# A change to a kernel

A Trainium2 kernel in Tile. Each change is traced through the code before it is run; then its result is given, and at the end why.

## The inputs

From the reference program:

~~~python
D_MODEL = 1024
BATCH = 1
SEQ = 1024
DEPTH = 1
D_MIX = D_MODEL
HEAD_DIM = 64
D_ATTN = D_MIX // 2
N_Q_HEADS = D_ATTN // HEAD_DIM
N_KV_HEADS = 2
Q_PER_KV = N_Q_HEADS // N_KV_HEADS
WINDOW = 128
BLOCK = WINDOW
D_SSM = D_MIX - D_ATTN
SSM_GROUP = 16
N_SSM_GROUPS = D_SSM // SSM_GROUP
STATE = 64
D_KV = N_KV_HEADS * HEAD_DIM
D_IN = D_ATTN + 2 * D_KV + D_SSM
D_FF = ((8 * D_MODEL // 3 + 127) // 128) * 128
N_MOD = 9
EPS = 1e-6
kernel_name = "hybrid_swa_sinks_s5_macaron_sandwich_adaln"
~~~

The reference program's inputs, by name, type and shape:

~~~text
x: float32 [1, 1024, 1024]
c: float32 [1, 1024]
w_ada: float32 [1, 1024, 9216]
b_ada: float32 [1, 9216]
g_pre_ff1: float32 [1, 1024]
g_post_ff1: float32 [1, 1024]
w1_gate: float32 [1, 1024, 2816]
w1_up: float32 [1, 1024, 2816]
w1_down: float32 [1, 2816, 1024]
g_pre_mix: float32 [1, 1024]
g_post_mix: float32 [1, 1024]
w_in: float32 [1, 1024, 1280]
attn_sinks: float32 [1, 8]
ssm_a_re: float32 [1, 32, 64]
ssm_a_im: float32 [1, 32, 64]
ssm_log_step: float32 [1, 32]
ssm_b_re: float32 [1, 32, 64, 16]
ssm_b_im: float32 [1, 32, 64, 16]
ssm_c_re: float32 [1, 32, 16, 64]
ssm_c_im: float32 [1, 32, 16, 64]
ssm_d: float32 [1, 512]
ssm_w_glu: float32 [1, 512, 512]
ssm_b_glu: float32 [1, 512]
g_attn_out: float32 [1, 512]
g_ssm_out: float32 [1, 512]
w_out: float32 [1, 1024, 1024]
g_pre_ff2: float32 [1, 1024]
g_post_ff2: float32 [1, 1024]
w2_gate: float32 [1, 1024, 2816]
w2_up: float32 [1, 1024, 2816]
w2_down: float32 [1, 2816, 1024]
~~~

## The kernel

This version passes the check below. Parts that the changes do not touch are left out, as marked.

~~~python
from contextlib import ExitStack
import numpy as np
import concourse.bass as bass
import concourse.tile as tile
from concourse import mybir
from concourse.masks import make_identity
from concourse._compat import with_exitstack
F32 = mybir.dt.float32
F32R = mybir.dt.float32r
I32 = mybir.dt.int32
AF = mybir.ActivationFunctionType
ALU = mybir.AluOpType
MUL, ADD, SUB, MAX, MIN = ALU.mult, ALU.add, ALU.subtract, ALU.max, ALU.min
P = 128
D = 1024
NK = 8
NT = 8
FF = 2816
NF = FF // P
EPS = 1e-6
NH = 8
BIG = 12582912.0
NEG = -1.0e30
@with_exitstack
def tile_layer(ctx: ExitStack, tc: tile.TileContext, a: dict, out: bass.AP, stage: str = "all"):
    nc = tc.nc
    pe, act, dve, pool, sp = nc.tensor, nc.scalar, nc.vector, nc.gpsimd, nc.sync
    cp = ctx.enter_context(tc.tile_pool(name="consts", bufs=1))
    sb = ctx.enter_context(tc.tile_pool(name="slots", bufs=1))
    sm = ctx.enter_context(tc.tile_pool(name="small", bufs=4))
    ps = ctx.enter_context(tc.tile_pool(name="banks", bufs=1, space=bass.MemoryType.PSUM))
    dr = ctx.enter_context(tc.tile_pool(name="dram", bufs=1, space=bass.MemoryType.DRAM))
    uid = [0]
    def slot(tag, shape, dt=F32):
        uid[0] += 1
        return sb.tile([P] + list(shape), dt, tag=tag, name=f"{tag}_{uid[0]}")
    def bank(tag, shape=(512,)):
        uid[0] += 1
        return ps.tile([P] + list(shape), F32, tag=tag, name=f"{tag}_{uid[0]}")
    def small(n, name):
        uid[0] += 1
# ... lines 42 to 49 stand in the diff
    def names(c, *idx):
        return tuple(f"{c}{i}" for i in idx)
    def split(hi, lo, src, eng=dve):
        act.copy(hi, src)
        eng.tensor_tensor(lo, src, hi.bitcast(F32), op=SUB)
    def mm3(psum, wh, wl, xh, xl, first, last, goes_on=False):
        pe.matmul(psum, wh, xh, start=first, stop=False, skip_group_check=goes_on)
        pe.matmul(psum, wh, xl, start=False, stop=False, skip_group_check=goes_on)
        pe.matmul(psum, wl, xh, start=False, stop=last, skip_group_check=goes_on)
    last_of = {}
    def pinned(f, *args, hold=True):
        traced = nc.cur_bb.bb.instructions
        n = len(traced)
        r = f(*args)
        for i in list(traced[n:]):
            prev = last_of.get(i.engine)
            if prev is not None:
                tc.add_manual_dep(
                    i, prev.name, mybir.DependencyInfo(mybir.DependencyClass.NoSync, mybir.DependencyReason.DATA),
                    reason="pinned",
                )
            if hold:
                last_of[i.engine] = i
        return r
    tr_rot = Rot("b6", "b7")
    o_rot = Rot(*names("h", *range(8)))
    ident = cp.tile([P, P], F32, name="ident")
    make_identity(nc, ident)
    ones = cp.tile([P, 2], F32, name="ones")
# ... lines 79 to 81 left out
    gsc = cp.tile([P, 3, 8], F32, name="gsc")
    ggc = cp.tile([P, 3, 8], F32, name="ggc")
    r8 = cp.tile([P, 16], F32, name="r8")
    rstd_a, rstd_s, ss_a = (cp.tile([P, 8], F32, name=x) for x in ("rstd_a", "rstd_s", "ss_a"))
    sink = cp.tile([P, NH], F32, name="sink")
    rows = cp.tile([8, 3, P], F32, name="rows")
    def load_c(eng):
        crow = slot("c0", [D])
        tc.keep_in_program_order(eng.dma_start(crow, a["c"].partition_broadcast(P)))
        act.activation(crow, crow, AF.Silu)
        return crow
    crow1 = slot("a24", [D])[0:1]
    tc.keep_in_program_order(sp.dma_start(crow1, a["c"].rearrange("(a d) -> a d", a=1)))
    ones_row = slot("h7", [P])[0:1]
    pool.memset(ones_row, 1.0)
    crow = slot("c0", [D])
    b_ada = cols[:, 0:72]
    gains = cols[:, 72:120].rearrange("p (v k) -> p v k", v=6)
    g_attn, g_ssm, b_glu, d_col = (cols[:, 120 + 4 * i : 124 + 4 * i] for i in range(4))
    x_d = [a["x"], dr.tile([NT, P, D], F32, name="x1_d"), dr.tile([NT, P, D], F32, name="x2_d"), out]
    row_d = dr.tile([3, D], F32, name="row_d")
    e_d = dr.tile([4, P, 4, 2, P], F32, name="e_d")
    f_d = dr.tile([4, P, 2, 4, P], F32, name="f_d")
# ... lines 105 to 113 stand in the diff
        dve.scalar_tensor_tensor(y, s, 1.5, y, op0=ADD, op1=MUL)
        return y
    def rstd_of(ss, n, count):
        v = small(n, "rsv")
        dve.tensor_scalar(v, ss, 1.0 / count, EPS, op0=MUL, op1=ADD)
        return rsqrt(v, n)
    def row_rstd(src, junk):
        ss = small(1, "ss")
        act.activation(junk, src, AF.Square, accum_out=ss)
        return rstd_of(ss, 1, D)
# ... lines 124 to 132 left out
    def mod(v):
        return modc[:, 8 * v : 8 * v + 8]
# ... lines 135 to 140 left out
    def gate_store(n):
        pt = bank(tr_rot(), [P])
# ... lines 143 to 147 left out
    def load_row(n, tag):
        r = slot(tag, [D])
        sp.dma_start(r, row_d[n].partition_broadcast(P))
        return r
    def turned(xs, b, scale=None):
        pt = bank(tr_rot(), [4, P])
# ... lines 154 to 161 left out
    def to_hf(t, xs, hf, *ns, scale=None):
        for b, n in enumerate(ns):
            pt = turned(xs, b, scale)
            for kk in range(4):
                k = 4 * b + kk
                dst = hf[k][:, t * P : (t + 1) * P]
# ... lines 168 to 181 left out
    def to_mix(t, xs, stage, b, i):
        pt = turned(xs, b)
        for kk in range(4):
            k = 4 * b + kk
            dst, src = by_j(stage[k], 16 * i, 16), pt[:, kk, :].rearrange("p (j l) -> p j l", j=8)
            scale, shift = gsc[:, 1, k : k + 1], mod(3)[:, k : k + 1]
# ... lines 188 to 192 left out
        pt = bank(f"b{4 + k % 4}", [4, P])
# ... lines 194 to 196 left out
        dst = stage.rearrange("p (j t l) -> p t j l", j=8, t=4)
        src = pt.rearrange("p t (j l) -> p t j l", j=8)
        scale, shift = gsc[:, 1, k : k + 1], mod(3)[:, k : k + 1]
# ... lines 200 to 207 left out
    def epilogue(n, t, f, grow, x_tag, j_tag, g_tag, normed, eng=dve):
# ... lines 209 to 211 left out
        eng.tensor_tensor(g, f, grow, op=MUL)
# ... lines 213 to 217 left out
    def epilogue_four(n, f, grow, junks, x_tags, junk_tag, normed):
        halves = slice(0, 512), slice(512, D)
        ss = small(8, "ss4")
        X = {}
# ... lines 222 to 234 left out
        def add(t):
            dve.scalar_tensor_tensor(X[t], f[t], X["r"][:, t : t + 1], X[t], op0=MUL, op1=ADD)
            sp.dma_start(x_d[n + 1][t], X[t])
            if normed:
                act.activation(slot(junk_tag, [D]), X[t], AF.Square, accum_out=X["ss"][:, t : t + 1])
        def second_norm():
            X["r"] = rstd_of(X["ss"], 4, D)
        def scaled(t):
            act.activation(f[t], X[t], AF.Identity, scale=X["r"][:, t : t + 1])
# ... lines 244 to 248 left out
    def epilogue_half(n, t, f, grow, x_tag, j_tag, normed):
        xt, junk = slot(x_tag, [D]), slot(j_tag, [D])
        sp.dma_start(xt, x_d[n][t])
        halves = slice(0, 512), slice(512, D)
        ss = small(2, "ssh")
        lo, hi = halves
# ... lines 255 to 273 left out
    class Weights:
        ORDER = ("1", "5", "6", "2", "7", "3", "4")
        FIRST = ("1", "2", "5", "6", "7", "3", "4")
        def __init__(self, w, first_tags, eng):
            self.w, self.first_tags, self.eng = w, first_tags, eng
            self.seq = [(u, m) for m in self.FIRST for u in (2, 3)]
            self.seq += [(u, m) for u in range(4, NF) for m in self.ORDER]
            self.raw, self.state, self.ops, self.n = {}, {}, {}, 0
            self.src, self.summed = {}, set()
            self.r_rot = Rot(*names("r", 0, 1, 2, 3))
            self.w_rot = Rot(*names("w", 0, 1, 2, 3))
            self.t_rot = Rot("t0", "t1")
        def load(self, u, c):
            if u >= NF or (u, c) in self.raw:
                return
            r = slot(self.r_rot(), [2, 512])
            sp.dma_start(r, self.w[u // 2, u % 2, c])
            self.raw[u, c] = r
            self.state.setdefault(u, {})
        def load_halves(self, u, c, tags):
            self.raw[u, c] = [slot(t, [512]) for t in tags]
            for f, r in enumerate(self.raw[u, c]):
                sp.dma_start(r, self.w[u // 2, u % 2, c][:, f])
            self.state.setdefault(u, {})
        def first(self, c):
# ... lines 299 to 308 stand in the diff
            self.summed.add(n)
            u, m = self.seq[n]
            for i in range(2):
                self.load(u, i)
            r0, r1, st = self.raw[u, 0], self.raw[u, 1], self.state[u]
            b11, b12, b21, b22 = r0[:, 0], r0[:, 1], r1[:, 0], r1[:, 1]
            if m == "5":
                dve.tensor_tensor(b11, b12, b11, op=SUB)
            if m == "6":
                st["t2"] = slot(self.t_rot(), [512])
                dve.tensor_tensor(st["t2"], b22, b11, op=SUB)
            if m == "7":
                dve.tensor_tensor(b12, b22, b12, op=SUB)
            if m == "4":
                dve.tensor_tensor(st["t2"], b21, st["t2"], op=SUB)
            self.src[n] = {"1": b11, "6": st.get("t2"), "2": b21, "5": b11, "7": b12, "3": b22, "4": st.get("t2")}[m]
        def conv(self, upto):
            while self.n < min(upto, len(self.seq)):
                u, m = self.seq[self.n]
                self.sum(self.n)
                op = slot(self.w_rot(), [2, 512], F32R)
                split(op[:, 0], op[:, 1], self.src.pop(self.n))
                self.ops[u, m] = op
                self.n += 1
                if m == "4":
                    for i in range(2):
                        self.load(u + 2, i)
# ... lines 336 to 342 stand in the diff
        def q(self, r, c, k):
            return self.hf[4 * c + k][:, 512 * r : 512 * r + 512]
        def put(self, name, k, src):
            o = slot(self.slots[name][k], [2, 512], F32R)
            split(o[:, 0], o[:, 1], src, self.eng if name == "a12" and k % 2 else dve)
            self.A.setdefault(name, []).append(o)
        def block(self, r, c, k):
            self.put(f"a{r + 1}{c + 1}", k, self.q(r, c, k))
        def summed(self, name, ks, f):
            q = {"s1": lambda k: self.q(1, 1, k), "s2": lambda k: self.q(1, 1, k), "s3": lambda k: self.q(1, 0, k),
                 "s4": lambda k: self.q(0, 1, k)}[name]
            ops = []
            for k in ks:
                f(k)
                o = slot(self.slots[name][k], [2, 512], F32R)
                act.copy(o[:, 0], q(k))
                self.A.setdefault(name, []).append(o)
                ops.append((o, q(k)))
# ... lines 361 to 365 left out
        def s1(self, *ks):
            q = self.q
            self.summed("s1", ks, lambda k: dve.tensor_tensor(q(1, 1, k), q(1, 0, k), q(1, 1, k), op=ADD))
        def s2(self, *ks):
            q = self.q
            self.summed("s2", ks, lambda k: dve.tensor_tensor(q(1, 1, k), q(1, 1, k), q(0, 0, k), op=SUB))
        def s3(self, *ks):
            q = self.q
            self.summed("s3", ks, lambda k: dve.tensor_tensor(q(1, 0, k), q(0, 0, k), q(1, 0, k), op=SUB))
        def s4(self, *ks):
            q = self.q
            self.summed("s4", ks, lambda k: dve.tensor_tensor(q(0, 1, k), q(0, 1, k), q(1, 1, k), op=SUB))
        def s12(self):
            q = self.q
            for k in range(4):
                dve.tensor_tensor(q(1, 1, k), q(1, 0, k), q(1, 1, k), op=ADD)
                self.put("s1", k, q(1, 1, k))
                dve.tensor_tensor(q(1, 0, k), q(0, 0, k), q(1, 0, k), op=SUB)
            for k in range(4):
                dve.tensor_tensor(q(1, 1, k), q(1, 1, k), q(0, 0, k), op=SUB)
                self.put("s2", k, q(1, 1, k))
                dve.tensor_tensor(q(0, 1, k), q(0, 1, k), q(1, 1, k), op=SUB)
        def s34(self):
            for k in range(4):
                self.put("s3", k, self.q(1, 0, k))
            for k in range(4):
                self.put("s4", k, self.q(0, 1, k))
        def first_part(self, r, c, k, us):
            x = self.A[f"a{r + 1}{c + 1}"][k]
# ... lines 395 to 401 stand in the diff
            for k in range(4):
                self.first_part(r, c, k, (0, 1))
                if between:
                    between(k)
        def first_done(self, r):
            for f in range(2):
                s = slot(o_rot(), [512])
                act.activation(s, self.pb[r, 0, f], AF.Silu)
                dve.tensor_tensor(s, s, self.pb[r, 1, f], op=MUL)
# ... lines 411 to 475 stand in the diff
    BANK_OF = {"1": 0, "6": 0, "7": 0, "4": 0, "2": 4, "5": 4, "3": 4}
    def down(n, wd, then, hook, last):
        g_d = g_ds[n // 2]
        ns = len(PRODUCTS) * NH_F
        L, R, raw, ops, late_ops, last_raw, last_ops = {}, {}, {}, {}, {}, {}, {}
        raw_rots = [Rot(*names("a", 20, 21, 22, 23)), Rot(*names("a", 11, 12, 13, 14, 15, 27)), Rot(*names("h", *range(6)))]
        a_rot, w_rot, piece_rot = Rot(*names("r", 0, 1, 2, 3)), Rot(*names("w", 0, 1, 2, 3)), Rot("t0", "t1")
        last_rot = Rot("a27", "w0", "w1", "r1")
        t1s, pb = {}, {}
        pieces = [(t, c, min(4, NH_F - c)) for t in range(4) for c in range(0, NH_F, 4)]
        state = {"load": 0, "sum": 0, "conv": 0, "lload": 0, "lconv": 0}
        def upto(key, n_, most, f):
            while state[key] < min(n_, most):
                f(state[key])
                state[key] += 1
        def load(s):
# ... lines 492 to 505 left out
        def sums(s):
            m, i = PRODUCTS[s // NH_F], s % NH_F
            k = s - NH_F - LAG
            if 0 <= k < NH_F:
                dve.tensor_tensor(R[k][:, 0], R[k][:, 1], R[k][:, 0], op=SUB)
            if m == "6":
                dve.tensor_tensor(L[i][:, 0], L[i][:, 0], R[i][:, 0], op=ADD)
            elif m == "5":
                t1s[i] = slot(piece_rot(), [512])
                dve.tensor_tensor(t1s[i], R[i][:, 1], L[i][:, 0], op=SUB)
            elif m == "3":
                dve.tensor_tensor(L[i][:, 1], L[i][:, 1], L[i][:, 0], op=SUB)
        def conv(s):
            m, i = PRODUCTS[s // NH_F], s % NH_F
            upto("load", s + 1, ns, load)
            upto("sum", s + 1, ns, sums)
            src = t1s.pop(i) if m == "5" else {"1": L, "2": L, "6": L, "3": R, "7": R}[m][i][:, m in "23"]
            g = raw.pop(s)
            x, w = slot(a_rot(), [2, 512], F32R), slot(w_rot(), [2, 512], F32R)
            split(x[:, 0], x[:, 1], g)
            split(w[:, 0], w[:, 1], src)
            ops[s] = (x, w)
            upto("load", s + 7 if s > 3 else s + 5, ns, load)
# ... lines 529 to 541 left out
        lo, hi = slice(0, 512), slice(512, D)
        on_first, on_both = epilogue_four(
            n, f, lambda: grow, Rot("h6", "h7"), names("a", 11, 12, 13, 14), "a15", then is not None)
        for s in range(ns):
# ... lines 546 to 551 left out
            pbs = pb[BANK_OF[m]]
            for t in range(4):
                tk = slice(t * P, (t + 1) * P)
# ... lines 555 to 567 left out
            if s == 2 * NH_F:
                grow = load_row(n, "c0")
# ... lines 570 to 611 left out
    mb = Rot(*names("b", *range(8)))
    class Stream:
        def __init__(self, items, r_rot, ahead):
            self.items, self.r_rot, self.ahead = items, r_rot, ahead
            self.raw, self.ready, self.i = {}, {}, 0
        def load(self, upto):
            while self.i < min(upto, len(self.items)):
                ap, shape = self.items[self.i][:2]
                r = slot(self.r_rot(), shape)
                sp.dma_start(r, ap)
                self.raw[self.i] = r
                self.i += 1
        def conv(self, i):
            if i >= len(self.items) or i in self.ready:
                return
            self.load(i + 1)
            ap, shape, th, tl, *gain = self.items[i]
            hi, lo = slot(th, shape, F32R), slot(tl, shape, F32R)
            r = self.raw.pop(i)
            if gain:
                act.activation(hi, r, AF.Identity, scale=gain[0])
                dve.scalar_tensor_tensor(lo, r, gain[0], hi.bitcast(F32), op0=MUL, op1=SUB)
            else:
                split(hi, lo, r)
            self.ready[i] = (hi, lo)
            self.load(i + 1 + self.ahead)
        def get(self, i):
            self.conv(i)
            return self.ready.pop(i)
    QKV = (0, 2, 1, 3, 4, 5)
    def mix_streams():
        sets = [("w2", "w3"), ("w0", "w1"), ("q4", "q3"), ("q0", "q1"), ("q2", "q5"), ("q6", "q7")]
# ... lines 644 to 650 stand in the diff
        return Stream(ins, Rot(*names("r", 2, 3, 0)), 2), Stream(us, Rot("w2", "w3"), 1), Stream(late, Rot("a18", "a19", "a20", "a21", "r0", "a9", "r0", "a9"), 1), Stream(shares, Rot(*names("w", 0, 1, 2, 3)), 3)
    def mix(hm, st, st_u, late, shares, todo, start):
        def hk(k, lo):
            return hm[lo][k]
        kT, vT = slot("a16", [D]), slot("a17", [D])
        qT = [slot(f"a{18 + m}", [D]) for m in range(4)]
        v_hi, v_lo = slot("a22", [NT, P], F32R), slot("a23", [NT, P], F32R)
        dsts = [kT, vT] + qT
        wq = {}
        def project(i, hf):
            pb = bank(mb(), [8, 64])
            project_in(i, hf, pb, range(NK))
            project_out(i, hf, pb)
        def project_in(i, hf, pb, ks):
            wh, wl = wq[i]
            for k in ks:
                xh, xl = (hk(k, lo).rearrange("p (j c) -> p j c", j=8)[:, :, 64 * hf : 64 * hf + 64] for lo in range(2))
                mm3(pb, wh[:, k, :], wl[:, k, :], xh, xl, k == 0, k == NK - 1)
        def project_out(i, hf, pb):
            blocks = dsts[i][:, 512 * hf : 512 * hf + 512].rearrange("p (t j l) -> p t j l", t=4, j=8)
            act.mul(blocks, pb.rearrange("p j (t l) -> p t j l", t=4), 0.125 if i >= 2 else 1.0)
            if i == 1:
                pt = bank(mb(), [4, P])
# ... lines 674 to 701 left out
        pinned(gate_columns, hold=False)
        project(1, 1)
        gate_store(1)
        bias = [slot(t, [4, 256]) for t in ("a24", "a25")]
# ... lines 706 to 708 left out
        A, E, SQ = {}, {}, {}
# ... lines 710 to 819 left out
        wo, mix_a = [], {}
# ... lines 821 to 908 left out
        def ss_out(q):
# ... lines 910 to 920 left out
            for gp in range(2):
                dst = yn.rearrange("p i (g b h) -> p b g i h", g=4, b=2)[:, gp]
                act.activation(dst, py[gp].rearrange("p g (i h) -> p g i h", i=8), AF.Gelu_apprx_tanh)
        def ss_turn(q):
            yn = Y.pop(q)
            y_t.append(slot(f"a{10 + q}", [D]))
            for ih in range(2):
                pt = bank(f"b{6 + ih}", [4, P])
                for i in range(4):
                    pe.transpose(pt[:, i, :], yn[:, 4 * ih + i, :], ident)
                dst = y_t[q].rearrange("p (t i l) -> p t i l", t=8, i=8)[:, :, 4 * ih : 4 * ih + 4, :]
# ... lines 932 to 936 left out
        acc = []
        def out_a(t):
            acc.append(slot(("r1", "c0", "r2", "r3", "a4", "a5", "a6", "a8")[t], [D]))
            hi, lo = (x[:, t % 2] for x in mix_a[t // 2])
            for dh in range(2):
                dk = slice(dh * 512, dh * 512 + 512)
# ... lines 943 to 946 left out
        def middle():
# ... lines 948 to 988 left out
            late.conv(4)
            shares.load(4)
            out_a(5)
            ss_turn(3)
            y_split(2)
            out_a(6)
# ... lines 995 to 1104 stand in the diff
        V = {}
        def T(name, shape=(16,)):
            if name not in V:
                V[name] = spr.tile([P] + list(shape), F32, name=name)
            return V[name]
        def exp_(dst, x):
            y, n, r, q, m = T("ex_y"), T("ex_n"), T("ex_r"), T("ex_q"), T("ex_m")
# ... lines 1112 to 1126 left out
        def step_base():
# ... lines 1128 to 1153 left out
            n, rd, t1, t2 = T("n"), T("rd"), T("t1"), T("t2")
            dve.tensor_scalar(n, zi, 0.15915494309189535, BIG, op0=MUL, op1=ADD)
            dve.tensor_scalar(n, n, BIG, None, op0=SUB)
            two_pi, src = 6.283185307179586, zi
            for bits in (5, 13, 21):
                c = np.round(two_pi * 2.0**bits) / 2.0**bits
                dve.scalar_tensor_tensor(rd, n, -float(c), src, op0=MUL, op1=ADD)
                two_pi, src = two_pi - c, rd
# ... lines 1162 to 1171 left out
            sn, cs = T("sn"), T("cs")
# ... lines 1173 to 1330 left out
    hf = [slot(f"q{k}", [D]) for k in range(NK)]
# ... lines 1332 to 1337 left out
    def load_in_order(tag, src, shape=(D,)):
# ... lines 1339 to 1346 left out
    def modulated(r, k, src, whole=True):
        x = g1.q(r, k // 4, k % 4)
        act.activation(x, src, AF.Identity, scale=gsc[:, 0, k : k + 1], bias=mod(0)[:, k : k + 1])
# ... lines 1350 to 1373 left out
        pt = bank(f"b{b}", [4, P])
# ... lines 1375 to 1382 left out
    def opening():
        for h in range(2):
            pc = bank(f"b{h}")
# ... lines 1386 to 1391 left out
        squares(0, 0, 1, eng=dve)
# ... lines 1393 to 1429 left out
        for k in range(4):
            g1.first_part(1, 0, k, (0,))
            if k % 2:
                for i in (k - 1, k):
                    pt = turn_in(1, 4 + i, diags, 6 + i % 2)
# ... lines 1435 to 1440 left out
        for k in range(4):
            g1.first_part(1, 0, k, (1,))
# ... lines 1443 to 1447 left out
        for k in range(4):
            g1.first_part(0, 1, k, (0, 1))
    xs = [load_in_order(f"a{t}", x_d[0][t]) for t in range(4)]
    sp.dma_start(cols, a["cols"])
    ada = [[load_in_order(ada_rot(), a["w_ada"][j]) for j in (8, 0)]]
    for u in range(2):
        w1.load(u, 0)
    ada += [[load_in_order(ada_rot(), a["w_ada"][j]) for j in (8 + k, k)] for k in range(1, 4)]
    xs += [load_in_order(f"a{t}", x_d[0][t]) for t in range(4, 8)]
    ss = [small(4, "s4") for _ in range(2)]
# ... lines 1458 to 1474 stand in the diff
                w1.load(u, i)
        g1.s1(0, 1, 2, 3)
        w1.conv(3)
        g1.first_done(0)
        g1.s2(0, 1, 2, 3)
        g1.first(1, 1)
        g1.first_done(1)
    pinned(second_half_1)
    ada_rest = [j for v in (2, 4, 3, 7, 6) for j in range(8 * v, 8 * v + 8)]
    rest_rot = Rot(*names("q", *range(6)))
    prep, stored, ada_raw = [], [], []
    def ada_step(i):
        while ada_rest and len(ada_raw) < 5:
            j = ada_rest.pop(0)
            ada_raw.append((j, ada_load(j, rest_rot())))
        if i % 14 in (1, 2, 3, 4, 5, 6, 7, 8, 9, 11):
            ada_block(*ada_raw.pop(0))
# ... lines 1492 to 1511 left out
    ins, us, late, shares = mix_streams()
    hm = [[], []]
    stages = {}
    def to_mix_(f, t):
# ... lines 1516 to 1522 left out
        def steps(t, b):
            if not stage and len(ts) > 1:
                stage.extend(slot(f"h{k}", [P * len(ts)]) for k in range(NK))
            elif not stage:
                for i in range(2):
                    x = slot(f"t{i}" if t == 6 else f"h{i}", [4, P])
                    stage.extend(x[:, k] for k in range(4))
# ... lines 1530 to 1534 left out
    def before_mix():
        ins.load(3)
        ins.conv(0)
    def dump(n):
        for t in range(NT):
            xt = slot("q0", [D])
            sp.dma_start(xt, x_d[n][t])
            sp.dma_start(out[t], xt)
    todo = down(0, a["w1_d"], to_mix_, hook2, before_mix)
    if stage == "ffn1":
        return dump(1)
# ... lines 1546 to 1575 stand in the diff
def layout(i):
    g = {k: np.asarray(v) for k, v in i.items()}
    c = np.ascontiguousarray
    o = {}
    o["x"] = c(g["x"][0].reshape(NT, 16, 8, D).transpose(0, 2, 1, 3).reshape(NT, P, D))
    o["c"] = c(g["c"][0])
# ... lines 1582 to 1596 left out
    wo = g["w_out"][0]
# ... lines 1598 to 1612 left out
    bias = np.where((dist >= 0) & (dist < P), -slope[:, None, None] * dist, NEG)
# ... lines 1614 to 1631 left out
~~~

## The check

Each version is built for the chip and then run in the instruction-level simulator with its race detector on. The run must end, and the outputs must be finite and agree with the reference within bounds. A version can fail by a data race, a semaphore race, a deadlock, NaN or inf, wrong values, a read of memory that it has not written, or a refusal by the build. The simulator fills memory that was never written with NaN and refuses most reads of bytes that still belong to an earlier tile. Tile gives a tile its slot at its first write; tiles of one tag take their slots in the order in which the code first writes them, while other ready work may be reordered; a deadlock over slots is found when the kernel is built.

## Change 1, to the kernel above

~~~diff
--- before.py
+++ after.py
@@ -42,8 +42,10 @@
         return sm.tile([P, n], F32, tag=f"s_{name}_{n}", name=f"s{uid[0]}")
     class Rot:
         def __init__(self, *tags):
-            self.tags, self.i = tags, 0
+            self.tags, self.i, self.ahead = tags, 0, []
         def __call__(self):
+            if self.ahead:
+                return self.ahead.pop(0)
             t = self.tags[self.i % len(self.tags)]
             self.i += 1
             return t
@@ -105,9 +107,11 @@
     tw_d = dr.tile([4, P, 2, 512], F32, name="tw_d")
     kp_d = dr.tile([512, 240], F32, name="kp_d")
     g_ds = [dr.tile([NF // 2, 7, P, 512], F32, name=f"g_d{i}") for i in range(2)]
-    def rsqrt(v, n):
+    def rsqrt(v, n, beside=None):
         s, y = small(n, "rss"), small(n, "rsy")
         act.activation(s, v, AF.Sqrt)
+        if beside:
+            beside()
         dve.reciprocal(y, s)
         dve.scalar_tensor_tensor(s, y, -0.5, y, op0=MUL, op1=MUL)
         dve.tensor_tensor(s, s, v, op=MUL)
@@ -299,10 +303,12 @@
             for u in range(2):
                 self.load(u, c)
                 for f in range(2):
-                    op = slot(self.w_rot() if c == 0 else self.first_tags[2 * u + f], [2, 512], F32R)
-                    r = self.raw[u, c]
-                    split(op[:, 0], op[:, 1], r[f] if isinstance(r, list) else r[:, f], self.eng if c == 0 else dve)
-                    self.ops[u, f, c] = op
+                    self.first_op(u, f, c)
+        def first_op(self, u, f, c):
+            op = slot(self.w_rot() if c == 0 else self.first_tags[2 * u + f], [2, 512], F32R)
+            r = self.raw[u, c]
+            split(op[:, 0], op[:, 1], r[f] if isinstance(r, list) else r[:, f], self.eng if c == 0 else dve)
+            self.ops[u, f, c] = op
         def sum(self, n):
             if n >= len(self.seq) or n in self.summed:
                 return
@@ -336,7 +342,8 @@
                 self.sum(self.n)
     A_OF = {"1": "a11", "2": "a12", "3": "s4", "4": "a22", "5": "s1", "6": "s2", "7": "s3"}
     class GateUp:
-        def __init__(self, n, wt, hf, slots, eng):
+        def __init__(self, n, wt, hf, slots, eng, bank_of=(0, 4)):
+            self.bank_of, self.U = bank_of, {}
             self.g_d, self.wt, self.hf, self.slots, self.eng = g_ds[n // 2], wt, hf, slots, eng
             self.pb_rot = Rot(*names("b", 0, 1, 2, 3, 4, 5))
             self.A, self.pb, self.st = {}, {}, {}
@@ -395,7 +402,7 @@
             for u in us:
                 for f in range(2):
                     if c == 0 and k == 0:
-                        self.pb[r, u, f] = bank(f"b{4 * r + 2 * u + f}")
+                        self.pb[r, u, f] = bank(f"b{self.bank_of[r] + 2 * u + f}")
                     w = self.wt.ops[u, f, c][:, :, k * P : (k + 1) * P]
                     mm3(self.pb[r, u, f], w[:, 0], w[:, 1], x[:, 0], x[:, 1], c == 0 and k == 0, c == 1 and k == 3)
         def first(self, r, c, between=None):
@@ -411,65 +418,65 @@
                 self.result(0, r, f, s)
             if r == 1:
                 with tc.high_priority():
-                    self.sums(0, [self.st[1, 0]] + [slot(o_rot(), [512]) for _ in range(3)])
+                    self.sums(0, [self.st[0, 1, 0]] + [slot(o_rot(), [512]) for _ in range(3)])
         def result(self, pair, r, f, s):
-            self.st[r, f] = s
+            self.st[pair, r, f] = s
             if (r, f) != (1, 0):
                 sp.dma_start(self.g_d[pair, {(0, 0): 0, (0, 1): 1, (1, 1): 3}[r, f]], s)
         def sums(self, pair, dst):
-            a11, a12, a21, a22 = (self.st[i] for i in ((0, 0), (0, 1), (1, 0), (1, 1)))
+            a11, a12, a21, a22 = (self.st.pop((pair, *i)) for i in ((0, 0), (0, 1), (1, 0), (1, 1)))
             s1, s2, s3, s4 = dst
             for m, d, x, y, op in ((7, s3, a11, a21, SUB), (5, s1, a21, a22, ADD), (6, s2, s1, a11, SUB), (3, s4, a12, s2, SUB)):
                 dve.tensor_tensor(d, x, y, op=op)
                 sp.dma_start(self.g_d[pair, m - 1], d)
-        def rest(self, hook, pin):
-            U = {}
-            wt = self.wt
-            CHAIN = {"1": 0, "6": 0, "7": 0, "4": 0, "5": 1, "3": 1, "2": 2}
-            def step(u, m):
-                op, x = wt.ops.pop((u, m)), self.A[A_OF[m]]
-                st = U.setdefault(u, {})
-                opens = m in "152"
-                if opens:
-                    st["b", CHAIN[m]] = bank(self.pb_rot())
-                pb = st["b", CHAIN[m]]
-                for k in range(4):
-                    wk = op[:, :, k * P : (k + 1) * P]
-                    mm3(pb, wk[:, 0], wk[:, 1], x[k][:, 0], x[k][:, 1], opens and k == 0, k == 3, m in "6743")
-                def done(r, f, src, dst):
-                    if u % 2 == 0:
-                        act.activation(dst, src, AF.Silu)
-                        st[r, f] = dst
-                    else:
-                        s = U[u - 1][r, f]
-                        dve.tensor_tensor(s, s, src, op=MUL)
-                        self.result(u // 2, r, f, s)
-                def new(key):
-                    st[key] = slot(o_rot(), [512])
-                    return st[key]
-                def add(dst):
-                    dve.tensor_tensor(dst, dst, pb, op=ADD)
-                    return dst
-                if m == "1":
-                    act.copy(new("c11"), pb)
-                elif m == "5":
-                    act.copy(new("c22"), pb)
-                elif m == "6":
-                    act.copy(new("c12"), pb)
-                elif m == "2":
-                    done(0, 0, add(st["c11"]), st["c11"])
-                elif m == "7":
-                    done(1, 1, add(st["c22"]), st["c22"])
-                elif m == "3":
-                    done(0, 1, add(st["c12"]), st["c12"])
-                elif m == "4":
-                    done(1, 0, pb, new("c21") if u % 2 == 0 else None)
-                    if u % 2:
-                        self.sums(u // 2, [st["c11"], st["c22"], st["c12"], slot(o_rot(), [512])])
-            for i, (u, m) in enumerate(wt.seq):
-                pin(wt.conv, i + 3)
-                pin(step, u, m)
-                hook(i)
+        CHAIN = {"1": 0, "6": 0, "7": 0, "4": 0, "5": 1, "3": 1, "2": 2}
+        def step(self, u, m):
+            U, wt, CHAIN = self.U, self.wt, self.CHAIN
+            op, x = wt.ops.pop((u, m)), self.A[A_OF[m]]
+            st = U.setdefault(u, {})
+            opens = m in "152"
+            if opens:
+                st["b", CHAIN[m]] = bank(self.pb_rot())
+            pb = st["b", CHAIN[m]]
+            for k in range(4):
+                wk = op[:, :, k * P : (k + 1) * P]
+                mm3(pb, wk[:, 0], wk[:, 1], x[k][:, 0], x[k][:, 1], opens and k == 0, k == 3, m in "6743")
+            def done(r, f, src, dst):
+                if u % 2 == 0:
+                    act.activation(dst, src, AF.Silu)
+                    st[r, f] = dst
+                else:
+                    s = U[u - 1][r, f]
+                    dve.tensor_tensor(s, s, src, op=MUL)
+                    self.result(u // 2, r, f, s)
+            def new(key):
+                st[key] = slot(o_rot(), [512])
+                return st[key]
+            def add(dst):
+                dve.tensor_tensor(dst, dst, pb, op=ADD)
+                return dst
+            if m == "1":
+                act.copy(new("c11"), pb)
+            elif m == "5":
+                act.copy(new("c22"), pb)
+            elif m == "6":
+                act.copy(new("c12"), pb)
+            elif m == "2":
+                done(0, 0, add(st["c11"]), st["c11"])
+            elif m == "7":
+                done(1, 1, add(st["c22"]), st["c22"])
+            elif m == "3":
+                done(0, 1, add(st["c12"]), st["c12"])
+            elif m == "4":
+                done(1, 0, pb, new("c21") if u % 2 == 0 else None)
+                if u % 2:
+                    self.sums(u // 2, [st["c11"], st["c22"], st["c12"], slot(o_rot(), [512])])
+        def rest(self, hook, pin, begin=0):
+            for i, (u, m) in enumerate(self.wt.seq):
+                if i >= begin:
+                    pin(self.wt.conv, i + 3)
+                    pin(self.step, u, m)
+                    hook(i)
     NH_F = NF // 2
     PRODUCTS = ("1", "2", "6", "5", "3", "7")
     LAG = 4
@@ -644,7 +651,7 @@
         ins = [(a["w_qkv"][i], [NK, P], *sets[j]) for j, i in enumerate(QKV)]
         us = [(a["w_u"][i], [2, 512], f"q{2 * i}", f"q{2 * i + 1}") for i in range(4)]
         outs = [("a24", "a25"), ("a26", "a27"), ("w0", "w1"), ("w2", "w3")]
-        outs2 = outs[:2] + [("a0", "a1"), ("a2", "a3")]
+        outs2 = [("a0", "a1"), ("a2", "a3")] + outs[:2]
         late = [(a["w_out"][i], [D], *outs[i], g_attn[:, i : i + 1]) for i in range(4)]
         late += [(a["w_glu"][i], [4, P], f"h{4 + 2 * (i % 2)}", f"h{5 + 2 * (i % 2)}") for i in range(4)]
         shares = [(a["w_out"][4 + i], [D], *outs2[i], g_ssm[:, i : i + 1]) for i in range(4)]
@@ -995,110 +1002,251 @@
             y_split(3)
             late.conv(5)
             out_a(7)
+            shares.conv(0)
+            shares.conv(1)
         pinned(middle)
+        halves = slice(0, 512), slice(512, D)
         mix_s = [[slot(f"a{16 + 2 * m + i}", [D], F32R) for i in range(2)] for m in range(4)]
         sqs = slot("a7", [D])
-        y_rot, s_rot = Rot("t0", "t1", "h0", "h1"), Rot("h2", "h3")
-        for m in range(4):
-            gh, gl = late.get(4 + m)
-            for hf in range(2):
-                tk = slice(hf * 512, hf * 512 + 512)
-                pb = bank(mb())
+        y_rot, s_rot, j_rot = Rot("t0", "t1", "h0", "h1"), Rot("h2", "h3"), Rot("t0", "t1", "h6", "h7")
+        hf, Y2 = [], {}
+        g2 = start(hf)
+        wt = g2.wt
+        def glu_out(j):
+            m, tk, y2 = j // 2, halves[j % 2], Y2.pop(j)
+            split(mix_s[m][0][:, tk], mix_s[m][1][:, tk], y2)
+            if m == 0:
+                act.activation(sqs[:, tk], y2, AF.Square)
+            else:
+                s2 = slot(s_rot(), [512])
+                act.activation(s2, y2, AF.Square)
+                dve.tensor_tensor(sqs[:, tk], sqs[:, tk], s2, op=ADD)
+        def glu():
+            for j in range(8):
+                m, tk = j // 2, halves[j % 2]
+                if j % 2 == 0:
+                    gh, gl = late.get(4 + m)
+                pb = bank(("b0", "b1", "b6", "b7")[j % 4])
                 for k in range(4):
                     mm3(pb, gh[:, k, :], gl[:, k, :], y_hl[k][0][:, tk], y_hl[k][1][:, tk], k == 0, k == 3)
-                y2 = slot(y_rot(), [512])
+                Y2[j] = y2 = slot(y_rot(), [512])
                 act.activation(y2, pb, AF.Sigmoid, bias=b_glu[:, m : m + 1])
                 dve.tensor_tensor(y2, y2, y_t[m][:, tk], op=MUL)
-                split(mix_s[m][0][:, tk], mix_s[m][1][:, tk], y2)
-                if m == 0:
-                    act.activation(sqs[:, tk], y2, AF.Square)
-                else:
-                    s2 = slot(s_rot(), [512])
-                    act.activation(s2, y2, AF.Square)
-                    dve.tensor_tensor(sqs[:, tk], sqs[:, tk], s2, op=ADD)
-            if m < 2:
-                late.conv(6 + m)
-            shares.conv(m)
-        wo = [shares.get(i) for i in range(4)]
-        grow = load_row(1, "a12")
-        hf = [slot(f"q{k}", [D]) for k in range(NK)]
-        g2 = start(hf)
-        wt = g2.wt
-        halves = slice(0, 512), slice(512, D)
-        j_rot = Rot(*names("h", 4, 5, 6, 7))
-        X, S = {}, {}
-        def share(t):
+                if j:
+                    glu_out(j - 1)
+                if j in (1, 3):
+                    shares.conv(2 + j // 2)
+                if j in (2, 4):
+                    late.conv(5 + j // 2)
+                if j == 4:
+                    wt.load(0, 0)
+        X, N, R, grow = {}, {}, {}, []
+        X_TAGS = "q4", "q5", "q6", "q7", "a10", "a11", "a13", "a27"
+        def x_load(t):
+            X[t] = slot(X_TAGS[t], [D])
+            sp.dma_start(X[t], x_d[1][t])
+        def share(t, dh, ms):
+            if ms[0] == 0:
+                X["p", t, dh] = bank(f"b{(2 * t + dh + 2) % 6}")
             tk = slice(t * P, (t + 1) * P)
-            pbs = [bank(f"b{(2 * t + dh) % 6}") for dh in range(2)]
-            for dk, pb in zip(halves, pbs):
-                for m in range(4):
-                    mm3(pb, mix_s[m][0][:, tk], mix_s[m][1][:, tk], wo[m][0][:, dk], wo[m][1][:, dk], m == 0, m == 3)
-            if t == 0:
-                pc = bank(tr_rot(), [8])
-                for i in range(NT):
-                    pe.matmul(pc[:, i : i + 1], sqs[:, i * P : (i + 1) * P], ones[:, 0:1], start=True, stop=True)
-                dve.tensor_copy(rstd_s, rstd_of(pc, 8, 512))
-            X[t] = slot(("a10", "a11", "a13")[t % 3], [D])
-            sp.dma_start(X[t], x_d[1][t])
+            for m in ms:
+                mm3(X["p", t, dh], mix_s[m][0][:, tk], mix_s[m][1][:, tk], wo[m][0][:, halves[dh]], wo[m][1][:, halves[dh]], m == 0, m == 3)
+        def share_all(t):
+            for dh in range(2):
+                share(t, dh, range(4))
+        def joined(t):
+            p = t // 2
             if t % 2 == 0:
-                S[t // 2] = small(4, "s4"), small(2, "ssn2")
-            ss = S[t // 2][0]
-            for dh, (dk, pb) in enumerate(zip(halves, pbs)):
-                f = acc[t][:, dk]
-                dve.scalar_tensor_tensor(f, pb, rstd_s[:, t : t + 1], f, op0=MUL, op1=ADD)
+                if p not in N:
+                    N[p] = small(4, "s4")
+                X["ss", p] = small(4, "s4")
+            for dh in range(2):
+                f = acc[t][:, halves[dh]]
+                dve.scalar_tensor_tensor(f, X.pop(("p", t, dh)), rstd_s[:, t : t + 1], f, op0=MUL, op1=ADD)
                 i = 2 * dh + t % 2
-                act.activation(slot(j_rot(), [512]), f, AF.Square, accum_out=ss[:, i : i + 1])
-            dve.tensor_tensor(acc[t], acc[t], grow, op=MUL)
-        def joined(p):
-            ss, sn = S[p]
-            dve.tensor_tensor(ss[:, 0:2], ss[:, 0:2], ss[:, 2:4], op=ADD)
-            r = rstd_of(ss[:, 0:2], 2, D)
+                act.activation(slot(j_rot(), [512]), f, AF.Square, accum_out=X["ss", p][:, i : i + 1])
+        def gated(t):
+            dve.tensor_tensor(acc[t], acc[t], grow[0], op=MUL)
+        def norm(p, shares_, residual, beside):
+            lo, hi = 0 if shares_ else 2, 4 if residual else 2
+            if shares_:
+                ss = X.pop(("ss", p))
+                dve.tensor_tensor(N[p][:, 0:2], ss[:, 0:2], ss[:, 2:4], op=ADD)
+            v = small(hi - lo, "rsv")
+            dve.tensor_scalar(v, N[p][:, lo:hi], 1.0 / D, EPS, op0=MUL, op1=ADD)
+            r = rsqrt(v, hi - lo, beside)
+            if shares_:
+                R[p] = r[:, 0:2]
+            if residual:
+                R["x", p - 1] = r[:, 2 - lo : hi - lo]
+        def added(p):
+            if p + 1 not in N:
+                N[p + 1] = small(4, "s4")
             for i in range(2):
                 t = 2 * p + i
-                dve.scalar_tensor_tensor(X[t], acc[t], r[:, i : i + 1], X[t], op0=MUL, op1=ADD)
+                dve.scalar_tensor_tensor(X[t], acc[t], R[p][:, i : i + 1], X[t], op0=MUL, op1=ADD)
                 sp.dma_start(x_d[2][t], X[t])
-                act.activation(acc[t], X[t], AF.Square, accum_out=sn[:, i : i + 1])
-            r = rstd_of(sn, 2, D)
+                act.activation(acc[t], X[t], AF.Square, accum_out=N[p + 1][:, 2 + i : 3 + i])
+        def scaled(p, second=dve):
             for i in range(2):
-                t = 2 * p + i
-                act.activation(acc[t], X[t], AF.Identity, scale=r[:, i : i + 1])
+                t, r = 2 * p + i, R["x", p][:, i : i + 1]
+                if i and second is dve:
+                    dve.tensor_scalar(acc[t], X[t], r, None, op0=MUL)
+                else:
+                    act.activation(acc[t], X[t], AF.Identity, scale=r)
         def turn(c, k):
-            pt = bank(tr_rot(), [4, P])
+            pt = bank(("b6", "b7")[k % 2], [4, P])
             for i in range(4):
                 pe.transpose(pt[:, i, :], acc[4 * c + i][:, k * P : (k + 1) * P], ident)
-            act.activation(
-                g2.q(c, k // 4, k % 4), pt.rearrange("p t q -> p (t q)"), AF.Identity,
-                scale=gsc[:, 2, k : k + 1], bias=mod(6)[:, k : k + 1],
-            )
-        for t in range(4):
-            share(t)
-            if t == 2:
-                joined(0)
-        share(4)
-        joined(1)
-        share(5)
-        for k in range(4):
-            turn(0, k)
-            g2.block(0, 0, k)
-        wt.load(0, 0)
-        wt.load_halves(1, 0, ("h0", "h1"))
-        share(6)
-        joined(2)
-        wt.first(0)
-        share(7)
-        joined(3)
+            X["t", c, k] = pt.rearrange("p t q -> p (t q)")
+        def turned_in(c, k):
+            dst, src = g2.q(c, k // 4, k % 4), X.pop(("t", c, k))
+            scale, shift = gsc[:, 2, k : k + 1], mod(6)[:, k : k + 1]
+            if k % 2:
+                dve.tensor_scalar(dst, src, scale, shift, op0=MUL, op1=ADD)
+            else:
+                act.activation(dst, src, AF.Identity, scale=scale, bias=shift)
+        def both_shares():
+            grow.append(load_row(1, "a12"))
+            for t in range(4):
+                x_load(t)
+            share(0, 0, range(4))
+            glu_out(7)
+            wt.load_halves(1, 0, ("h0", "h1"))
+            share(0, 1, range(2))
+            pc = bank("b6", [8])
+            for i in range(NT):
+                pe.matmul(pc[:, i : i + 1], sqs[:, i * P : (i + 1) * P], ones[:, 0:1], start=True, stop=True)
+            share(0, 1, range(2, 4))
+            dve.tensor_copy(rstd_s, rstd_of(pc, 8, 512))
+            wt.load_halves(0, 1, ("h2", "h3"))
+            wt.load_halves(1, 1, ("h4", "h5"))
+            for t in range(4, 7):
+                x_load(t)
+            share_all(1)
+            joined(0)
+            wt.first_op(0, 0, 0)
+            gated(0)
+            wt.first_op(0, 1, 0)
+            share_all(2)
+            joined(1)
+            wt.first_op(1, 0, 0)
+            gated(1)
+            norm(0, True, False, lambda: wt.first_op(1, 1, 0))
+            share_all(3)
+            joined(2)
+            added(0)
+            gated(2)
+            share_all(4)
+            joined(3)
+            norm(1, True, True, lambda: gated(3))
+            scaled(0, act)
+            share_all(5)
+            joined(4)
+            added(1)
+            share_all(6)
+            norm(2, False, True, lambda: gated(4))
+            scaled(1)
+            joined(5)
+            hf.extend(slot(f"q{k}", [D]) for k in range(NK))
+            turn(0, 0)
+            turn(0, 1)
+            share(7, 0, range(4))
+            norm(2, True, False, lambda: gated(5))
+            turned_in(0, 0)
+            turned_in(0, 1)
+            g2.block(0, 0, 0)
+            joined(6)
+            g2.block(0, 0, 1)
+            gated(6)
+            turn(0, 2)
+            turn(0, 3)
+            share(7, 1, range(4))
+            x_load(7)
+            turned_in(0, 2)
+            turned_in(0, 3)
+            g2.block(0, 0, 2)
+            g2.first_part(0, 0, 0, (0, 1))
+            turn(0, 4)
+            joined(7)
+            g2.block(0, 0, 3)
+            added(2)
+            g2.first_part(0, 0, 1, (0, 1))
+            turn(0, 5)
+            gated(7)
+            turned_in(0, 4)
+            turned_in(0, 5)
+            g2.block(0, 1, 0)
+            g2.first_part(0, 0, 2, (0, 1))
+            turn(0, 6)
+            norm(3, True, True, lambda: g2.block(0, 1, 1))
+            wt.first_op(0, 0, 1)
+            scaled(2)
+            wt.first_op(0, 1, 1)
+            turned_in(0, 6)
+            g2.first_part(0, 0, 3, (0, 1))
+            turn(0, 7)
+            wt.first_op(1, 0, 1)
+            turned_in(0, 7)
+            wt.first_op(1, 1, 1)
+            for u, i in ((2, 0), (3, 0), (2, 1), (3, 1)):
+                wt.load(u, i)
+            g2.first_part(0, 1, 0, (0, 1))
+            added(3)
+            g2.block(0, 1, 2)
+            g2.first_part(0, 1, 1, (0, 1))
+            norm(4, False, True, lambda: g2.block(0, 1, 3))
+            scaled(3)
+            g2.first_part(0, 1, 2, (0, 1))
+            turn(1, 0)
+            turn(1, 1)
+            o_rot.ahead, o_rot.i = [*names("h", *range(8)), "t1", *names("h", 0, 1, 4, 5, 6, 7)], 0
+            wt.w_rot.ahead = list(names("a", 0, 1, 2, 3))
+            g2.pb_rot.ahead = list(names("b", 4, 5, 6, 7, 6, 7))
+            wt.conv(1)
+            g2.first_part(0, 1, 3, (0, 1))
+            turned_in(1, 0)
+            turned_in(1, 1)
+            turn(1, 2)
+            turn(1, 3)
+            wt.conv(2)
+            turned_in(1, 2)
+            turned_in(1, 3)
+            g2.first_done(0)
+            g2.step(2, "1")
+            turn(1, 4)
+            turn(1, 5)
+            g2.block(1, 0, 0)
+            g2.block(1, 0, 1)
+            wt.conv(3)
+            turned_in(1, 4)
+            turned_in(1, 5)
+            g2.step(3, "1")
+            turn(1, 6)
+            turn(1, 7)
+            g2.block(1, 0, 2)
+            wt.conv(4)
+            g2.block(1, 0, 3)
+            turned_in(1, 6)
+            turned_in(1, 7)
+            g2.step(2, "2")
+            g2.block(1, 1, 0)
+            g2.block(1, 1, 1)
+            g2.step(3, "2")
+            g2.block(1, 1, 2)
+            g2.block(1, 1, 3)
+            g2.first(1, 0)
+            g2.s1(0, 1, 2, 3)
+            g2.s2(0, 1, 2, 3)
+            wt.conv(6)
+            g2.first(1, 1)
+            g2.s3(0, 1, 2, 3)
+            g2.first_done(1)
+        pinned(glu)
+        wo = [shares.get(i) for i in range(4)]
         if stage == "mix":
             return None
-        g2.first(0, 0, lambda k: [turn(0, 4 + 2 * k + i) for i in range(2)] if k < 2 else None)
-        for k in range(4):
-            g2.block(0, 1, k)
-        wt.first(1)
-        g2.first(0, 1, lambda k: [turn(1, 2 * k + i) for i in range(2)])
-        for k in range(4):
-            g2.block(1, 0, k)
-        g2.first(1, 0)
-        for k in range(4):
-            g2.block(1, 1, k)
+        pinned(both_shares)
         return g2
     def prep_phases():
         spr = ctx.enter_context(tc.tile_pool(name="ssm", bufs=1))
@@ -1458,17 +1606,6 @@
     ada += [[load_in_order(ada_rot(), a["w_ada"][j]) for j in (8 + k, k)] for k in range(4, 7)]
     pinned(opening)
     sp.dma_start(sink, a["sinks"].partition_broadcast(P))
-    def second_half(g):
-        for i in range(2):
-            g.wt.load(2, i)
-        for i in range(2):
-            g.wt.load(3, i)
-        g.first_done(0)
-        g.wt.conv(3)
-        g.s12()
-        g.first(1, 1)
-        g.first_done(1)
-        g.s34()
     def second_half_1():
         for u in (2, 3):
             for i in range(2):
@@ -1546,30 +1683,31 @@
     def start(hf):
         return GateUp(2, Weights(a["w2_gu"], names("a", 16, 17, 18, 19), dve), hf, {
             "a11": names("a", 7, 9, 14, 15), "a12": names("a", 20, 21, 22, 23), "a21": names("a", 24, 25, 26, 27),
-            "s4": names("a", 24, 25, 26, 27), "a22": names("a", 10, 11, 12, 13), "s1": names("a", 8, 4, 5, 6),
-            "s2": names("a", 0, 1, 2, 3), "s3": names("a", 16, 17, 18, 19)}, dve)
+            "s3": names("a", 24, 25, 26, 27), "a22": names("a", 10, 11, 12, 13), "s1": names("a", 8, 4, 5, 6),
+            "s2": names("a", 0, 1, 2, 3), "s4": names("a", 16, 17, 18, 19)}, dve, (0, 0))
     g2 = mix(hm, ins, us, late, shares, todo, start)
     if stage in ("u", "ypre"):
         return
     if stage == "mix":
         return dump(2)
-    second_half(g2)
     last_c, last_ada, last_raw = [], list(range(64, 72)), []
     def hook3(i):
-        if i < 5:
+        if 5 <= i < 9:
+            g2.s4(i - 5)
+        if i < 10:
             return
         if not last_c:
             last_c.append(load_c(pool))
         while last_ada and len(last_raw) < 3:
             j = last_ada.pop(0)
             last_raw.append((j, ada_load(j, rest_rot())))
-        if last_raw and i > 8 and i % 2:
+        if last_raw and i > 13 and i % 2:
             ada_block(*last_raw.pop(0), last_c[0])
         if i == 40:
             gate_row(2, 8, True)
         if i == 44:
             gate_store(2)
-    g2.rest(lambda i: pinned(hook3, i), pinned)
+    g2.rest(lambda i: pinned(hook3, i), pinned, 4)
     down(2, a["w2_d"], None, lambda i: None, lambda: None)
 def _cols(v, n):
     return np.asarray(v, dtype=np.float32).reshape(n, P).T
~~~

### Trace

1. The diff, in order.
   - `Rot` gains an `ahead` list, and `rsqrt` gains a `beside` callback.
   - `first` is split into `first_op`.
   - `GateUp` gains `bank_of` and `U`. `st` is keyed by pair. `step` becomes a method, and `rest` gets `begin`.
   - `outs2` puts a0..a3 first, and `shares.conv(0)`, `(1)` move into `middle`.
   - The glu loop, the shares and the start of the second gate-up become the pinned `glu` and `both_shares`.
   - `second_half` goes. The s3 and s4 tags swap, bank bases become (0, 0), `hook3` makes s4, and `rest` begins at 4.

2. Python state. `start(hf)` receives an empty list, and `hf.extend(...)` later fills the same object, before `turned_in(0, 0)` calls `g2.q`. In `first_done(1)` the list `[self.st[0, 1, 0]] + ...` is built before `sums` pops the four keys. For g1, `bank_of` (0, 4) gives the old 4*r. `load_halves` and `load` both set `state`, so `sum` finds its entry. No name is missing.

3. Late and shares streams. `late.conv(4)` loads item 5 (a9), conv 5 loads item 6 (r0), conv 6 loads item 7 (a9).
   - At j=2 conv 6 writes h4,h5, whose item 4 was read at j=0,1. At j=4 conv 7 writes h6,h7, read at j=2,3. `late.get` at j=4 and 6 finds each ready.
   - `wt.load(0, 0)` takes r0 after raw 6 was consumed.
   - Shares 2 and 3 (j=1,3) write a24..a27, which the late weights left after `out_a(7)`.
   - The raws in w0..w3 are consumed by j=3, before `first_op(0, 0, 0)` writes w0.

4. Does `shares.conv(0)` in `middle` wait for something behind it? It writes a0,a1. The earlier holder of a0..a3 stands in left-out lines, as do the `y_split` tags. The printed lines show no reader of a0..a3 in `glu`, so no cycle can be shown.

5. `glu` slots. Y2 goes t0,t1,h0,h1 twice, and `glu_out(j - 1)` trails by one, so a reuse four later is free. Banks b0,b1,b6,b7 are read by the Sigmoid of their own j. `load_halves(1, 0, ("h0", "h1"))` follows `glu_out(7)`. h2,h3 and h4,h5 are likewise past their last readers.

6. Share banks `(2t+dh+2)%6`: t0 b2,b3; t1 b4,b5; t2 b0,b1; t3 b2,b3; t4 b4,b5; t5 b0,b1; t6 b2,b3; t7 b4,b5.
   - Share 3 follows `joined(0)`, share 4 `joined(1)`, share 5 `joined(2)`, share 6 `joined(3)`, share 7 `joined(4)`.
   - `first_part(0, 0, 0)` opens b0..b3 after `joined(5)` and `joined(6)`.
   - pc on b6 follows glu j=6.
   - No PE instruction waits on a reader written later.

7. Norm bookkeeping.
   - norm(0) uses columns 0:2. norm(1) uses 0:4, with 2:4 from `added(0)`, whose N[1] came from `joined(2)`. R["x",0] is then r[:, 2:4].
   - `norm(2, False, True)` has lo=2, so r[:, 0:2] is R["x",1]. `norm(2, True, False)` then gives R[2].
   - norm(3) has `joined(6)`, `joined(7)` and `added(2)` before it. norm(4) has `added(3)`.
   - Gating of tiles 2p and 2p+1 precedes each `added(p)`: gated(3) sits inside norm(1), gated(4) and gated(5) inside the two norm(2) calls.
   - Tag `s_s4_4` has four buffers and at most three live tiles. `rsy_2` and `rsy_4` also stay below four.

8. X slots. q4..q7 hold X[0..3], last read by `scaled(1)`, and hf is first written after that. a10,a11,a13 load after glu's last y_t read. a27 is wo[3]'s low part, and `x_load(7)` comes after `share(7, 1, range(4))`. a12 (grow) is last read by `gated(7)`, before `block(1, 1, 2)`.

9. Turns. b6 and b7 alternate, and each `turn` comes after the `turned_in` of its previous tile: turn(0,6) after turned_in(0,4), turn(1,0) after turned_in(0,6), turn(1,6) after turned_in(1,4). acc 0..3 are scaled before turn(0,0), and acc 4..7 by `scaled(3)` before turn(1,0).

10. Weights. w_rot gives w0..w3 to c=0; c=1 uses a16..a19 after the last share.
    - Loads (2,0),(3,0),(2,1),(3,1) take r1,r2,r3,r0 after turn(0,7), the last read of acc 0, 2 and 3 in r1,r2,r3. r0's raw was consumed by `first_op(0, 1, 0)`.
    - `ahead` gives a0..a3 to ops 0..3, after wo[0] and wo[1] are done. `conv(6)` puts ops 4,5 in w0,w1 after `first(1, 0)`, the last reader of c=0.
    - s2 takes a0..a3 after step(3,"2").

11. `o_rot.ahead`.
    - `first_done(0)` h0,h1; c11 of units 2 and 3 in h2,h3; `first_done(1)` h4,h5, then sums h6,h7,t1.
    - Unit 2 and 3 c22: h0,h1. c12: h4,h5. c21: h6. Last sums slot: h7.
    - h2,h3 are skipped while c11 lives. t1 is wanted next by sum(7) in `rest`, after it was written.
    - For unit 4 the rotation starts at h0, after `sums(1)`.

12. Gate-up banks. Steps take b4,b5 after `joined(7)`, then b6,b7 after turned_in(1,7), then b6,b7 again for "5". `first(1, 0)` reopens b0..b3 after `first_done(0)`. Unit 4 starts at b0. Chain 1 on b6,b7 ends at i=11, and `ada_block` waits for i>13. By the Trainium skill's PSUM page, the opening matmul clears the bank's written bits; the "6743" steps do not open, so they accumulate in their own bank.

13. Sums. s1 = q10+q11, s2 = that − q00, s3 = q00−q10, s4 = q01−s2: the same algebra as `s12`. `block` has copied all originals first. s3's a24..a27 follow `first(1, 0)`, and s4's a16..a19 follow `first(1, 1)`. `hook3` makes s4 at i=5..8 and "3" reads it at i=10. q0.. are reloaded only from i=10.

14. Operands. The new `tensor_scalar` from PSUM has one PSUM tensor and fp32 pointer scalars, and writes SBUF. This is legal for VectorE.

15. Weighing. No printed line shows a cycle, a stale value or an overlap. The riskiest new access is the pinned write of a0,a1 by `shares.conv(0)`, whose earlier holder is not printed. Among printed ones it is the reuse of a0..a3 for ops and then s2, closed by `g2.step(3, "2")` standing before `g2.s2(0, 1, 2, 3)`. The forecast is a pass, with a slot deadlock as the remaining risk.

Verdict before the run: it passes the check (chance of passing: 80 in 100).

### Result

The version passed the check.

## Why change 1 passed

A near version deadlocked:

~~~text
DeadlockException: Deadlock detected!
Tile q4_1644_9734 (needed by I-9735, InstDMACopy from kernel.py::130) is waiting for a slot of tag 'q4' of pool 'slots' (bufs=1); all of that tag's slots are held by q4_1520_8967.
Tile a20_1961_12271 (needed by I-12272, InstDMACopy from kernel.py::501) is waiting for a slot of tag 'a20' of pool 'slots' (bufs=1); all of that tag's slots are held by a20_1550_9108.
Tile a21_1965_12281 (needed by I-12282, InstDMACopy from kernel.py::501) is waiting for a slot of tag 'a21' of pool 'slots' (bufs=1); all of that tag's slots are held by a21_1555_9134.
[cut]
~~~

From that version to this one:

~~~diff
--- before.py
+++ after.py
@@ -1239,5 +1239,5 @@
             g2.s1(0, 1, 2, 3)
             g2.s2(0, 1, 2, 3)
-            wt.conv(7)
+            wt.conv(6)
             g2.first(1, 1)
             g2.s3(0, 1, 2, 3)
@@ -1694,5 +1694,5 @@
     def hook3(i):
         if 5 <= i < 9:
-            pinned(g2.s4, i - 5)
+            g2.s4(i - 5)
         if i < 10:
             return
~~~

The tightest place is tag `t1`. `o_rot.ahead` gives it to the last result of `sums` in `first_done(1)`, and `Weights.t_rot` gives it to the second "6" sum, n = 7. `wt.conv(6)` ends with `self.sum(self.n)` at n = 6, which takes only `t0`. `first_done(1)` then writes `t1`, and sum 7 follows in `rest`.

With `wt.conv(7)`, sum 7 takes `t1` first and holds it until unit 3's "4". That stands later in the pinned VectorE order than the `first_done(1)` write that needs the slot: a cycle.

The near version's other line also closes a cycle. `hook3` already runs under `pinned`, so `pinned(g2.s4, i - 5)` chains the same instructions twice. The outer pass ties the first to `last_of`, already the last of that group. The plain call avoids this.

The printed part of the message names neither pair, and the rest of it is cut. Its `q4` holder is likely `hf[4]`, which s4 reads. Its `a20` and `a21` holders are likely a12 operands, read by "2" steps in `rest`. Both fit either cycle. Neither line was run alone. The rule comes from the code: no slot or order edge may wait on work that stands later in the same engine's pinned order.

On a chip. No chip run of this version is shown, and a pass in the simulator leaves that open.

The trace in hindsight. Step 11 decided it: "t1 is wanted next by sum(7) in `rest`, after it was written". The recount agrees: h0,h1, then h2,h3, then h4,h5, then h6,h7,t1, while `conv(6)` reaches only sum 6 on `t0`. Step 13 placed s4 at i = 5..8 but did not ask how `hook3`, itself pinned, orders those instructions; this was the near version's second cycle. Step 4, and step 15's choice of riskiest write, rested on left-out lines about a0 and a1. The pass settles that doubt for the build.

To carry over. When conversions are moved ahead inside pinned code, follow the look-ahead call `self.sum(self.n)` too, and check that any tag it shares with another rotation is not held past a later write in that order. Check also that no function already run under `pinned` calls `pinned` on its own instructions.
